# A change to a kernel

A Trainium2 kernel in raw Bass. Each change is traced through the code before it is run; then its result is given, and at the end why.

## The inputs

From the reference program:

~~~python
D_MODEL = 1024
BATCH = 1
SEQ = 512
DEPTH = 2
HEAD_DIM = 64
ROPE_THETA = 10000.0
Q_BLOCK = 128
A_HEADS = 8
A_KV_HEADS = 2
A_WINDOW = 128
B_HEADS = 4
IDX_HEADS = 4
IDX_DIM = 64
IDX_TOPK_MAX = 256
IDX_W_SCALE = (IDX_HEADS * IDX_DIM) ** -0.5
C_HEADS = 4
C_NOPE = 64
C_ROPE = 32
C_V = 64
C_Q_RANK = 256
C_KV_RANK = 128
A_Q = A_HEADS * HEAD_DIM
A_KV = A_KV_HEADS * HEAD_DIM
B_Q = B_HEADS * HEAD_DIM
B_KV = HEAD_DIM
IDX_Q = IDX_HEADS * IDX_DIM
IN_SPLITS = (A_Q, A_KV, A_KV, B_Q, B_KV, B_KV, IDX_Q, IDX_DIM, IDX_HEADS, C_Q_RANK, C_KV_RANK, C_ROPE)
IN_COLS = A_Q + 2 * A_KV + B_Q + 2 * B_KV + IDX_Q + IDX_DIM + IDX_HEADS + C_Q_RANK + C_KV_RANK + C_ROPE
MIX_WIDTH = A_HEADS * HEAD_DIM + B_HEADS * HEAD_DIM + C_HEADS * C_V
N_EXPERTS = 16
N_GROUPS = 4
EXPERTS_PER_GROUP = N_EXPERTS // N_GROUPS
TOP_K = 2
D_EXPERT = 256
DEEPNORM_ALPHA = (2 * DEPTH) ** 0.25
DEEPNORM_BETA = (8 * DEPTH) ** -0.25
LN_EPS = 1e-5
RMS_EPS = 1e-6
N_A_LAYERS = DEPTH // 2
def setup_inputs(seed=0):
    out = dict(first_inputs(seed))
    for name, value in second_inputs(seed + 1).items():
        if name != "x":
            out[name + "_2"] = value
    return out
def setup_inputs(seed=0):
    import zlib
    import numpy as np
    out = dict(_drawn_inputs(seed))
    spreads = {}
    factors = {'attn_sinks': 6.903, 'c_q_norm_g': 8.0, 'c_kv_norm_g': 8.0}
    for name, (base, spread) in spreads.items():
        noise = np.random.default_rng([zlib.crc32(name.encode()), seed]).standard_normal(out[name].shape)
        drawn = base * np.exp(spread * noise) if base else spread * noise
        out[name] = __import__('jax').numpy.asarray(drawn.astype(out[name].dtype))
    for name, factor in factors.items():
        out[name] = (out[name] * factor).astype(out[name].dtype)
    return out
~~~

## The kernel

This version passes the check below. Parts that the changes do not touch are left out, as marked.

~~~python
from contextlib import ExitStack
import numpy as np
import concourse.bass as bass
from concourse import mybir
F32, F32R, I32 = mybir.dt.float32, mybir.dt.float32r, mybir.dt.int32
ALU = mybir.AluOpType
ACT = mybir.ActivationFunctionType
AX = mybir.AxisListType
P, T, D, L = 128, 512, 1024, 2
KD = D // P
NT = T // P
HD = 64
# ... lines 13 to 15 left out
E, TOKG = 16, 4
RING = 2
SLOT = 12 * P + 32
GK = 11
# ... lines 20 to 22 left out
J_ROPE, N_ROPE, J_UP, J_OUT, N_JOBS = 6, 11, 17, 18, 18 + 8 + 96
# ... lines 24 to 27 left out
W_FULL, W_KR, W_VA, W_VB, W_UP, W_DOWN = KD * P, KD * 64, KD * P, KD * 68, 12 * P, GK * P
TWO_PI = (6.28125, 0.0019350051879882812, 3.019916050561733e-07)
PI_BELOW = 3.1415925
def build_program(nc, a, out):
    gates_dram = nc.dram_tensor("gates_scratch", (E, T), F32, kind="Internal").ap()
    keys_dram = [nc.dram_tensor(f"keys_scratch_{n}", (P, KD * T), F32R, kind="Internal").ap() for n in ("hi", "lo")]
    with ExitStack() as ctx:
        cursor = [(nc.sbuf_base + 63) // 64 * 64]
        def sb(name, shape, dt=F32):
            size = int(np.prod(shape[1:])) * 4
            t = nc.alloc_sbuf_tensor_at(name, shape, dt, offset=cursor[0])
            cursor[0] += (size + 31) // 32 * 32
            assert cursor[0] <= nc.sbuf_usable_end, name
            return t
        def flat(t):
            return t[:, :, :].rearrange("p k t -> p (k t)")
        def one(ap, i):
            return ap[bass.ds(i, 1)].rearrange("a p n -> (a p) n")
        x = sb("x", [P, KD, T])
        xs_hi, xs_lo = sb("xs_hi", [P, KD, T], F32R), sb("xs_lo", [P, KD, T], F32R)
# ... lines 48 to 53 stand in the diff
        small = sb("small", [P, 64])
        ngain = sb("ngain", [P, 13, KD])
        col = sb("attn_cols", [P, 4, 8])
        region0 = cursor[0]
# ... lines 58 to 76 left out
        gb, sg, hh = sb("gate_bcast", [P, T]), sb("silu", [P, T]), sb("hidden", [P, T])
# ... lines 78 to 82 left out
        u0, uw = sb("pool_u", [P, 16 + T]), sb("pool_sum", [P, 2, 16 + T])
# ... lines 84 to 86 left out
        dtab = sb("d_tab", [P, 2, T])
        dcol = sb("d_cols", [P, 2])
        dq, dv = sb("d_heads", [P, 6, T]), sb("d_v", [P, NT, 384])
# ... lines 90 to 95 left out
        yd = sb("y_dilated", [P, KD, T])
        ps = ctx.enter_context(nc.psum_tensor("ps", [P, 8, T], F32))
        STAT, RB, MB = 2, 3, 4
        sem = lambda name: ctx.enter_context(nc.semaphore(name))
        const_landed, layer_landed, late_landed = sem("const_landed"), sem("layer_landed"), sem("late_landed")
        mask_landed = sem("mask_landed")
# ... lines 102 to 104 left out
        acc_full = sem("acc_full")
        acc_free = [sem(f"acc_free{b}") for b in range(RING)]
        consts_made = sem("consts_made")
        tile_ready, xs_hi_done, xs_ready = sem("tile_ready"), sem("xs_hi_done"), sem("xs_ready")
        sq_ready, sq_used = sem("squares_ready"), sem("squares_used")
        x_new, x_landed = sem("x_new"), sem("x_landed")
        stat_in, stat_full, rstd_ready, rb_full = sem("stat_in"), sem("stat_full"), sem("rstd_ready"), sem("rb_full")
        rot_ready = sem("rot_ready")
        act_copied, heads_ready, qc_ready = sem("act_copied"), sem("heads_ready"), sem("qc_ready")
        kr_ready, kr_copied = sem("kr_ready"), sem("kr_copied")
        c_tile, c_hi_done, c_ready = sem("c_tile"), sem("c_hi_done"), sem("c_ready")
        v_evacuated, v_turned = sem("v_evacuated"), sem("v_turned")
        logits_copied, logits_full = sem("logits_copied"), sem("logits_full")
        ix_full, ix_relu, ix_used = sem("ix_full"), sem("ix_relu"), sem("ix_used")
        s_full, masked, p_exp, p_norm = sem("s_full"), sem("masked"), sem("p_exp"), sem("p_norm")
        pt_full, pt_copied = sem("pt_full"), sem("pt_copied")
        o_full, o_hi_done, o_split = sem("o_full"), sem("o_hi_done"), sem("o_split")
        h_ready, c_copied, wr_hi_done = sem("h_ready"), sem("c_copied"), sem("w_router_hi")
# ... lines 123 to 128 stand in the diff
        hk_stored, hk_landed, pos_landed = sem("hk_stored"), sem("hk_landed"), sem("pos_landed")
        k_hi_done, k_ready = sem("k_hi_done"), sem("k_ready")
        tab_in, tab_done = sem("tab_in"), sem("tab_done")
        y_final, out_stored = sem("y_final"), sem("out_stored")
        JL, AL = N_JOBS // 2, N_ACC // 2
        SECOND = ["ffn0", "pool", "ffn1", "ffn2", "dilated", "ffn3"]
        PAIRS = {"f": 30, "p": 12, "d": 24}
        JS = {n: L * JL + sum(PAIRS[m[0]] for m in SECOND[:i]) for i, n in enumerate(SECOND)}
        AS = {n: L * AL + JS[n] - L * JL for n in SECOND}
        FILL = {"ffn0": 5, "pool": 6, "pool_out": 7, "ffn1": 8, "ffn2": 9, "dilated": 10, "ffn3": 11}
        NORM = {n: 6 + i for i, n in enumerate(
            ["ffn0", "ffn0_out", "pool", "pool_out", "ffn1", "ffn1_out", "ffn2", "ffn2_out",
             "dilated", "dilated_out", "ffn3", "ffn3_out"])}
        SQ = {n: 8 * (i - 6) + 32 for n, i in NORM.items()}
        X_NEW = {"ffn0": None, "pool": 0, "ffn1": 8, "ffn2": 16, "dilated": 24, "ffn3": 32}
        GAIN = {"ffn0": 0, "ffn0_out": 1, "pool": 2, "pool_out": 3, "ffn1": 4, "ffn1_out": 5, "ffn2": 6,
                "ffn2_out": 7, "dilated": 8, "dilated_out": 9, "ffn3": 10, "ffn3_out": 11, "keys": 12}
        COPIES = 12
        def units():
            for t in range(4):
                for h in range(2):
                    for qt in range(NT):
                        r, k0 = slice(64 * h, 64 * h + 64), max(qt - 1, 0)
                        yield dict(q=heads[r, t, qt * P:qt * P + P], keys=[(heads[r, 4, k0 * P:qt * P + P], 0)],
                                   W=(qt - k0 + 1) * P, mask=mask_a[:, (0 if qt else P):2 * P], scale=0.125,
                                   sink=4 * h + t, v=[va[:, b, 64 * h:64 * h + 64] for b in range(k0, qt + 1)],
                                   row=64 * h, tile=t, at=qt * P)
            for h in range(4):
                for qt in range(NT):
                    yield dict(q=qc[0:96, h, qt * P:qt * P + P], keys=[(kc[0:96, h, 0:qt * P + P], 0)],
                               W=(qt + 1) * P, mask=mask_c[:, (3 - qt) * P:T], scale=96 ** -0.5, sink=None,
                               v=[vc[:, b, 64 * h:64 * h + 64] for b in range(qt + 1)],
                               row=64 * (h % 2), tile=6 + h // 2, at=qt * P)
            for h in range(4):
                for qt in range(NT):
                    r = slice(64 * (h % 2), 64 * (h % 2) + 64)
                    yield dict(q=heads[r, 5 + h // 2, qt * P:qt * P + P], keys=[(heads[r, 7, 0:qt * P + P], 0)],
                               W=(qt + 1) * P, mask=maskb[:, qt, 0:(qt + 1) * P], scale=0.125, sink=None,
                               v=[vb[:, b, 0:64] for b in range(qt + 1)],
                               row=64 * (h % 2), tile=4 + h // 2, at=qt * P)
        def units_d():
            for h in range(2):
                r = slice(64 * h, 64 * h + 64)
                for c in range(4):
                    cols = slice(c * P, c * P + P)
                    yield dict(q=[dq[r, g, cols] for g in range(3)],
                               keys=[(dq[r, 3, :], 0), (dq[r, 4, cols], T), (dq[r, 5, cols], T + P)],
                               W=T + 2 * P, mask=c, scale=0.125, sink=None,
# ... lines 177 to 179 left out
        def by_class(t, ordered=False):
            return t.rearrange("p (c i) -> p c i", c=4) if ordered else t.rearrange("p (i c) -> p c i", c=4)
# ... lines 182 to 185 left out
        DEEP = dict(ring=4, scores=3, exps=2, mix=1, o_hi=2, o_lo=3, banks=(2, 3, 0, 1))
# ... lines 187 to 257 left out
                    def pair(p):
                        with sp.Fori(1, 3) as i:
                            for s in range(2):
                                load(j + p * 5 + i, s, W_FULL, one(a["d_qk"], p * 6 + 2 * i + s))
                        with sp.Fori(0, 2) as i:
                            for s in range(2):
                                load(j + p * 5 + 3 + i, s, KD * 96, one(a["d_v"], p * 4 + 2 * i + s))
# ... lines 265 to 277 left out
        def _(pool):
# ... lines 279 to 297 left out
            for t, d in ((hs_hi, keys_dram[0]), (hs_lo, keys_dram[1])):
                pool.dma_start(d, t[:, GK - KD:GK, :].rearrange("p k t -> p (k t)")).then_inc(hk_stored, 16)
# ... lines 300 to 303 left out
            hold(pool, place_free, L + 3)
            pool.dma_start(flat(mask_d), a["mask_d"]).then_inc(mask_landed, 16)
        @block.tensor
        def _(pe):
            def three(o, lh, ll, rh, rl_, start, stop):
                pe.matmul(o, lh, rh, start=start, stop=False)
                pe.matmul(o, lh, rl_, start=False, stop=False)
                return pe.matmul(o, ll, rh, start=False, stop=stop)
# ... lines 312 to 325 stand in the diff
                    last = pe.transpose(ps[:, bank, t * N:t * N + N], rot[0:N, b, t * P:t * P + P], ident[0:N, 0:N])
                last.then_inc(v_turned, 1)
            def stats(n, tables):
                pe.wait_ge(stat_in, n + 1)
                for i, t in enumerate(tables):
                    for q in range(NT):
                        last = pe.matmul(ps[:, STAT, 4 * i + q:4 * i + q + 1], t[:, q * P:q * P + P], ones[:, 0:1],
                                         start=True, stop=True)
                last.then_inc(stat_full, 1)
            def add_stats(n0, m, values=None):
                pe.wait_ge(sq_ready, n0 + m + 1)
                for q in range(NT):
                    at = slice(q * P, q * P + P)
                    if values is not None:
                        pe.matmul(ps[:, STAT, 0:8], values[:, m, at], pick[:, 8 * q + 32:8 * q + 40],
                                  start=m == 0 and q == 0, stop=False)
# ... lines 342 to 350 stand in the diff
                        tile_job(m)
                    if m >= 2:
                        add_stats(n0, m - 2, values)
            def spread(n, banks):
                pe.wait_ge(rstd_ready, n + 1)
                for i, b in enumerate(banks):
                    for q in range(NT):
                        last = pe.matmul(ps[:, b, q * P:q * P + P],
                                         small[:, 4 * i + q:4 * i + q + 1].to_broadcast([P, P]), ident[:, :],
                                         start=True, stop=True)
                last.then_inc(rb_full, 1)
            def scores(un, n, F):
                b = F["banks"][n % len(F["banks"])]
                q = un["q"] if isinstance(un["q"], list) else [un["q"]]
                for i, (k, at) in enumerate(un["keys"]):
                    w = k.shape[-1]
                    last = pe.matmul(ps[:, b + at // T, at % T:at % T + w], q[i], k, start=True, stop=True)
                last.then_inc(s_full, 1)
            def transposes(un, n, c0, probs, bank, ring):
                pe.wait_ge(p_norm, c0 + n + 1)
                for i in range(un["W"] // P):
                    last = pe.transpose(ps[:, bank + i // 4, (i % 4) * P:(i % 4) * P + P], probs[:, n % ring, i * P:i * P + P],
                                        ident[:, :])
                last.then_inc(pt_full, 1)
            def mix(un, n, c0, probs_t, o):
# ... lines 376 to 379 left out
                for i in range(nb):
                    last = pe.matmul(o, un["v"][i], probs_t[:, i * P:i * P + P], start=(i == 0), stop=(i == nb - 1))
                last.then_inc(o_full, 1)
            def attend(U, c0, F, probs, t_bank, probs_t, o_of):
                N = len(U)
# ... lines 385 to 401 left out
            with pe.Fori(0, L) as l:
# ... lines 403 to 458 left out
                for k in range(KD):
                    pe.wait_ge(xs_ready, l * 16 + 8 + k + 1)
                    last = three(ps[0:E, 1, :], wr_hi[:, k * E:k * E + E], wr_lo[:, k * E:k * E + E],
# ... lines 462 to 464 left out
                for t in range(NT):
                    last = pe.transpose(ps[:, STAT, t * E:t * E + E], gates_t[:, t * P:t * P + P], ident[0:E, 0:E])
# ... lines 467 to 473 left out
                for t in range(NT):
                    last = pe.transpose(ps[0:E, STAT, t * P:t * P + P], rt[:, 0, t * E:t * E + E], ident[:, :])
                last.then_inc(gt_full, 1)
                with pe.Fori(0, 3) as q:
                    with pe.Fori(1, 8) as i:
                        gate_up(q, i)
                    with pe.Fori(0, 4) as i:
                        for s in range(2):
                            job(jm + q * 12 + 8 + i, s, cm + q * 12 + 8 + i, s, hs_hi, hs_lo,
                                waits=(h_ready, l * 32 + q * 8) if s == 0 else None)
                    gate_up(q + 1, 0)
                with pe.Fori(1, 8) as i:
                    gate_up(3, i)
# ... lines 487 to 503 stand in the diff
                            for s in range(2):
                                job(j + 11 + i, s, c + 11 + i, s, hs_hi, hs_lo, K=GK, waits=h_tiles if s == 0 else None)
                with_stats(SQ[name + "_out"],
                           lambda m: job(j + 26 + m // 2, m % 2, c + 26 + m // 2, m % 2, hs_hi, hs_lo, K=GK,
                                         waits=h_tiles if m == 0 else None))
# ... lines 509 to 518 stand in the diff
                        job(j + 4 + g, s, c + 4 + g, s, po_hi[:, 2 * g:2 * g + 2, :], po_lo[:, 2 * g:2 * g + 2, :], K=2)
                with_stats(SQ["pool_out"], lambda m: job(j + 8 + m // 2, m % 2, c + 8 + m // 2, m % 2, xs_hi, xs_lo,
                                                         waits=(xs_ready, FILL["pool_out"] * 8) if m == 0 else None))
# ... lines 522 to 537 stand in the diff
                            if i == 3:
                                pe.wait_ge(act_copied, L * COPIES + p * 4 + 1)
                            turn(2 * L + p * 4 + i - 1, (i - 1) % 2, 96, 6 + (i - 1) % 2)
                    pe.wait_ge(act_copied, L * COPIES + p * 4 + 2)
                    turn(2 * L + p * 4 + 3, 1, 96, 7)
                    pe.wait_ge(heads_ready, L * N_ROPE + p * 6 + 6)
                    pe.wait_ge(act_copied, L * COPIES + p * 4 + 4)
# ... lines 545 to 550 stand in the diff
                spread(NORM["dilated_out"], [RB])
            dense("ffn0")
            pooling()
            dense("ffn1")
            dense("ffn2")
            dilated()
            dense("ffn3")
        @block.scalar
        def _(act):
            copy = lambda o, i: nc.scalar.activation(o, i, ACT.Copy)
            def split(jp, s, n, free_at=None):
                act.wait_ge(w_landed[s], 16 * jp + 16)
# ... lines 563 to 582 stand in the diff
                    act.wait_ge(tile_ready, 8 * f + m + 1)
                    for o in (x[:, m, :], xs_hi[:, m, :]):
                        last = nc.scalar.activation(o, norm_tile(m), ACT.Identity, bias=lng[:, g + 1, m:m + 1],
                                                    scale=lng[:, g, m:m + 1])
                    last.then_inc(xs_hi_done, 1)
            def rotate(c2, b, full):
                act.wait_ge(acc_full, c2 + 1)
                for h in range(4):
                    last = copy(rot[32 * h:32 * h + 32, b, :], ps[32 * (h ^ 1):32 * (h ^ 1) + 32, b, :])
                last.then_inc(rot_ready, 1)
            def exps(un, n, c0, probs, ring):
# ... lines 594 to 598 left out
                nc.scalar.activation(probs[:, b, 0:un["W"]], probs[:, b, 0:un["W"]], ACT.Exp, bias=col[:, b, 0:1],
                                     scale=-1.0, accum_out=col[:, b, 1:2]).then_inc(p_exp, 1)
            def attend(U, c0, F, probs, probs_t, t_bank, o_of, hi_of):
                N = len(U)
                for n in range(F["exps"]):
                    exps(U[n], n, c0, probs, F["ring"])
                for n in range(N + F["o_hi"]):
                    if n + F["exps"] < N:
                        exps(U[n + F["exps"]], n + F["exps"], c0, probs, F["ring"])
                    if n < N:
                        W = U[n]["W"]
# ... lines 610 to 613 left out
                        src = ps[:, tb, 0:W] if W <= T else ps[:, tb:tb + 2, :].rearrange("p b t -> p (b t)")[:, 0:W]
                        copy(probs_t(n)[:, 0:W], src).then_inc(pt_copied, 1)
                    m = n - F["o_hi"]
# ... lines 617 to 627 stand in the diff
                    for s in range(2):
                        split(j1 + i, s, n_w, 2 * (c1 + i) + s + 1)
                        act.wait_ge(acc_free[s], c1 + 2 + i)
                        square(n0 + 2 * i + s, s, Y[:, bass.ds(2 * i + s, 1), :])
                if n_next is not None:
                    split(j1 + 3, 0, n_next, 2 * (c1 + 3) + 1)
                for s in range(2):
                    act.wait_ge(acc_free[s], c1 + 5)
                    square(n0 + 6 + s, s, Y[:, 6 + s:7 + s, :])
                if n_next is not None:
# ... lines 638 to 645 left out
            with act.Fori(0, L) as l:
# ... lines 647 to 688 left out
                for n, (qt, h) in enumerate(IX):
# ... lines 690 to 692 left out
                    nc.scalar.activation(rl[:, n % 2, 0:(qt + 1) * P], ps[:, 2 + n % 2, 0:(qt + 1) * P], ACT.Relu,
                                         scale=1.0 / 16).then_inc(ix_relu, 1)
# ... lines 695 to 711 left out
                def gate_up(q):
                    with act.Fori(0, 8) as i:
                        silu_pair(jm + q * 12 + i, cm + q * 12 + i, l * 32 + q * 8 + i, W_FULL, W_FULL)
# ... lines 715 to 718 left out
                            split(jm + q * 12 + 9 + i, s, W_FULL, 2 * (cm + q * 12 + 8 + i) + s + 1)
                gate_up(3)
                down_squares(l * 16 + 8, jm + 45, cm + 44, W_FULL, W_FULL)
# ... lines 722 to 729 stand in the diff
                        nc.scalar.activation(dtab[:, i, :], dtab[:, i, :], ACT.Sin).then_inc(tab_done, 1)
                if name == "ffn2":
                    for m in range(KD):
                        act.wait_ge(hk_ready, m + 1)
                        copy(by_class(hs_hi[:, GK - KD + m, :], True), by_class(y[:, m, :])).then_inc(hk_hi_done, 1)
                act.preload_act_table(ACT.Silu)
# ... lines 736 to 743 stand in the diff
                                split(jg + 12 + i, s, W_DOWN, 2 * (c_g + 11 + i) + s + 1)
                        for s in range(2):
                            split(jg + 15, s, W_FULL, 2 * (c_g + 14) + s + 1)
# ... lines 747 to 754 stand in the diff
                act.wait_ge(c_tile, 3 * L + m + 1)
                copy(po_hi[:, m, :], tmp[:, m % 2, :]).then_inc(k_hi_done, 1)
            for m in range(8):
                n_w = 2 * P if m < 6 else W_FULL
                split(j + 5 + m // 2, m % 2, n_w, 2 * c + 8 + m + 1)
                act.wait_ge(tile_ready, 8 * FILL["pool_out"] + m + 1)
                copy(xs_hi[:, m, :], tmp[:, m % 2, :]).then_inc(xs_hi_done, 1)
            down_squares(SQ["pool_out"], j + 9, c + 8, W_FULL, W_FULL)
# ... lines 763 to 770 stand in the diff
                for i in range(6):
                    split(jp + 1 + i // 2, i % 2, W_FULL if i < 4 else KD * 96, 2 * cp + i + 1)
                    rotate(2 * cp + i, i % 2, True)
                for i in range(5):
                    if i < 4:
                        act.wait_ge(acc_full, 2 * cp + 7 + i)
                        copy(rot[0:96, i % 2, :], ps[0:96, i % 2, :]).then_inc(v_evacuated, 1)
                        act.drain().then_inc(acc_free[i % 2], 1)
                        split(jp + 4 + i // 2, i % 2, KD * 96 if i < 2 else W_FULL, 2 * cp + 7 + i)
                    if i >= 1:
                        act.wait_ge(v_turned, 2 * L + p * 4 + i)
                        copy(dv[:, :, 96 * (i - 1):96 * i],
                             ps[:, 6 + (i - 1) % 2, 0:384].rearrange("p (t n) -> p t n", t=4)).then_inc(act_copied, 1)
                attend(UD, L * UNITS + p * 8, WIDE, dprob, lambda n: dprobt[:, :], lambda n: 6,
                       lambda un, n: ps[un["row"]:un["row"] + 64, n % 2, 0:P],
                       lambda un: dm_hi[un["row"]:un["row"] + 64, bass.ds(p, 1), un["at"]:un["at"] + P])
            down_squares(SQ["dilated_out"], j + 21, c + 20, 4 * P, W_FULL, yd)
            dense("ffn3", last=True)
        @block.vector
        def _(v):
            V = nc.vector
            tt, ts, stt = V.tensor_tensor, V.tensor_scalar, V.scalar_tensor_tensor
# ... lines 793 to 809 stand in the diff
                    v.wait_ge(stat_full, n0 + 1)
                else:
                    v.wait_ge(sq_used, n0 + KD + 2)
# ... lines 813 to 862 left out
            def rope(a2, r, b, dst, cos, sin):
                v.wait_ge(acc_full, a2 + 1)
                v.wait_ge(rot_ready, r + 1)
                tt(dst, ps[:, b:b + 1, :], cos, ALU.mult)
                tt(tmp[:, b:b + 1, :], rot[:, b:b + 1, :], sin, ALU.mult).then_inc(acc_free[b], 1)
                v.drain()
                tt(dst, dst, tmp[:, b:b + 1, :], ALU.add).then_inc(heads_ready, 1)
# ... lines 870 to 877 left out
                V.tensor_tensor_reduce(probs[:, b, 0:W], src, m, -un["scale"], init, ALU.add, ALU.min,
                                       col[:, b, 0:1]).then_inc(masked, 1)
            def attend(U, c0, F, probs, o_of, hi_of, lo_of, between=None):
                N = len(U)
# ... lines 882 to 887 left out
                for n in range(N + F["o_lo"]):
# ... lines 889 to 902 left out
                    if n < N:
                        W = U[n]["W"]
# ... lines 905 to 925 left out
            def router():
# ... lines 927 to 962 left out
                V.tensor_reduce(total, rt[:, 6, :].rearrange("p (t e) -> p t e", e=E), AX.X, ALU.add)
                v.drain()
                V.reciprocal(inv, total)
# ... lines 966 to 976 stand in the diff
                    tt(hh[:, :], hh[:, :], gb[:, :], ALU.mult)
                    v.drain()
                    if last_of_gate:
                        v.drain().then_inc(gb_used, 1)
                h3 = hh[:, :].rearrange("p (a t) -> p a t", a=1)
                ts(hs_hi[:, bass.ds(k, 1), :], h3, 1.0, None, ALU.mult)
                v.drain()
                tt(hs_lo[:, bass.ds(k, 1), :], h3, hs_hi[:, bass.ds(k, 1), :].bitcast(F32), ALU.subtract).then_inc(h_ready, 1)
            v.sem_inc(w_split, RING)
            for b in range(RING):
                v.sem_inc(acc_free[b], 1)
# ... lines 988 to 999 left out
            with v.Fori(0, L) as l:
# ... lines 1001 to 1019 left out
                cos, sin = tabs[:, 0:1, :], tabs[:, 1:2, :]
# ... lines 1021 to 1088 left out
                def experts(q):
                    with v.Fori(0, 4) as e:
                        for f in range(2):
                            for s in range(2):
                                split(jm + q * 12 + 1 + 2 * e + f, s, W_FULL)
                            hidden(cm + q * 12 + 2 * e + f, l * 32 + q * 8 + 2 * e + f, 2 * e + f,
                                   gate=(l * 16 + q * 4 + e) * 16 + 16, last_of_gate=(f == 1))
# ... lines 1096 to 1098 left out
                        for s in range(2):
                            split(jm + q * 12 + 9 + i, s, W_FULL)
                            out_tile(cm + q * 12 + 8 + i, s, 2 * i + s, y, True)
                experts(3)
# ... lines 1103 to 1134 stand in the diff
                        keys_input()
                        gate_up(0, GK - KD)
                        v.wait_ge(hk_stored, 32)
# ... lines 1138 to 1146 stand in the diff
                    out_tiles(jg + 12, c_g + GK, W_DOWN, not (last and g == 1), y, g == 1)
                    if g == 0:
# ... lines 1149 to 1156 stand in the diff
                V.tensor_copy(turns, sum1[:, :].bitcast(I32))
                v.drain()
                ts(ang, turns, dcol[:, 0:1], None, ALU.mult)
                v.drain()
                for i, shift in ((0, 0.25), (1, 0.0)):
                    ts(turns, ang, 1.0 / (2 * np.pi), shift, ALU.mult, ALU.add)
                    v.drain()
                    ts(turns, turns, 12582912.0, None, ALU.add)
# ... lines 1165 to 1171 left out
                    if i == 0:
                        ts(o, o, float(np.pi / 2), None, ALU.add)
                        v.drain()
                    ts(o, o, PI_BELOW, -PI_BELOW, ALU.min, ALU.max).then_inc(tab_in, 1)
            def keys_input():
                for m in range(KD):
                    stt(y[:, m, :], x[:, m, :], ngain[:, GAIN["keys"], m:m + 1], ps[:, RB, :], ALU.mult, ALU.mult).then_inc(hk_ready, 1)
                for m in range(KD):
                    v.wait_ge(hk_hi_done, m + 1)
# ... lines 1181 to 1189 stand in the diff
            v.wait_ge(late_landed, 32)
            for m in range(KD):
                g = m // 2
# ... lines 1193 to 1199 stand in the diff
                for i in range(g + 1):
                    dst = uw[:, i % 2, :]
                    v.drain()
                    tt(dst[:, 16:16 + T], src[:, 16:16 + T], src[:, 16 - (1 << i):16 + T - (1 << i)], ALU.add)
                    src = dst
                v.drain()
                t = tmp[:, m % 2, :]
                stt(t, src[:, 16:16 + T], 1.0 / (2 << g), u0[:, 16:16 + T], ALU.mult, ALU.subtract)
# ... lines 1208 to 1210 left out
                tt(t[:, 0:16], t[:, 0:16], u0[:, 16:32], ALU.subtract).then_inc(c_tile, 1)
                v.wait_ge(k_hi_done, m + 1)
                v.drain()
                tt(po_lo[:, m, :], t, po_hi[:, m, :].bitcast(F32), ALU.subtract).then_inc(k_ready, 1)
            for m in range(KD):
                split(j + 5 + m // 2, m % 2, 2 * P if m < 6 else W_FULL)
                v.wait_ge(acc_full, 2 * c + 8 + m + 1)
                v.drain()
                ts(tmp[:, m % 2, :], ps[:, m % 2, :], pgain[:, m:m + 1], None, ALU.mult).then_inc(tile_ready, 1)
                v.wait_ge(xs_hi_done, 8 * FILL["pool_out"] + m + 1)
# ... lines 1221 to 1253 stand in the diff
def columns(w):
    return np.stack([tiles(w[:, i:i + P]) for i in range(0, w.shape[1], P)])
def rope_rows(rows, dim, positions):
    inv = (1.0 / (np.float32(10000.0) ** (np.arange(0, dim, 2, dtype=np.float32) / dim))).astype(np.float32)
# ... lines 1258 to 1289 left out
def lay_out(i):
# ... lines 1291 to 1297 left out
        pair = [aq[:, 64 * h:64 * h + 64] for t in range(4) for h in (t, 4 + t)]
# ... lines 1299 to 1324 left out
    F = i["ffn_w_gate_2"].shape[-1]
# ... lines 1326 to 1352 left out
~~~

## The check

Each version is built for the chip and then run in the instruction-level simulator with its race detector on. The run must end, and the outputs must be finite and agree with the reference within bounds. A version can fail by a data race, a semaphore race, a deadlock, NaN or inf, wrong values, a read of memory that it has not written, or a refusal by the build. The simulator fills memory that was never written with NaN and refuses most reads of bytes that still belong to an earlier tile. The race detector takes semaphore waits and drains, with what follows from them, as order. Queue order serves between TensorE's matmuls and transposes, except in the row-tile case below; on another engine it does not order a compute instruction's write after an earlier compute instruction's read, whatever the distance. It also counts as data races, when nothing orders them, two engines on one PSUM bank and 32-partition quadrant, reads included; two matmuls from different row tiles of one tiling mode into one bank and quadrant; and two Pool instructions in which different Q7 cores both read or both write the same 16 partitions, the cores being counted from each operand's start partition. A wait on an engine's compute instruction covers its earlier compute instructions. Most reads of SBUF or PSUM bytes last written under another tensor's name are refused, padding included.

## Change 1, to the kernel above

~~~diff
--- before.py
+++ after.py
@@ -48,6 +48,7 @@
         stage = sb("w_stage", [P, RING, SLOT])
         w_hi, w_lo = sb("w_hi", [P, RING, SLOT], F32R), sb("w_lo", [P, RING, SLOT], F32R)
         sum1, sum2, sq = sb("sum1", [P, T]), sb("sum2", [P, T]), sb("squares", [P, 2, T])
+        rstd = sb("rstd", [P, T])
         tmp, rot = sb("tmp", [P, 2, T]), sb("rotated", [P, 2, T])
         ident, ones = sb("ident", [P, P]), sb("ones", [P, 1])
         pick = sb("pick", [P, 64])
@@ -123,6 +124,7 @@
         wr_ready, r_tanh, gates_ready = sem("w_router_ready"), sem("router_tanh"), sem("gates_ready")
         gt_full, gt_copied, gates_stored = sem("gates_t_full"), sem("gates_t_copied"), sem("gates_stored")
         gb_landed, gb_used = sem("gate_landed"), sem("gate_used")
+        gate_scaled = sem("gate_scaled")
         sg_ready, sg_used = sem("silu_ready"), sem("silu_used")
         place_free = sem("place_free")
         hk_ready, hk_hi_done, hk_split = sem("hk_ready"), sem("hk_hi_done"), sem("hk_split")
@@ -312,14 +314,17 @@
             def begin(jp, s, ap, b):
                 pe.wait_ge(w_split, 2 * jp + s + 1 + RING)
                 pe.wait_ge(acc_free[b], ap + 1)
-            def job(jp, s, ap, b, hi, lo, K=KD, M=P, waits=None):
+            def job(jp, s, ap, b, hi, lo, K=KD, M=P, waits=None, behind=None):
                 begin(jp, s, ap, b)
                 for k in range(K):
                     if waits is not None:
                         pe.wait_ge(waits[0], waits[1] + k + 1)
                     last = three(ps[0:M, b, :], w_hi[:, s, k * M:k * M + M], w_lo[:, s, k * M:k * M + M],
                                  hi[:, k, :], lo[:, k, :], k == 0, k == K - 1)
-                last.then_inc(acc_full, 1)
+                    if k == K - 1:
+                        last.then_inc(acc_full, 1)
+                    if behind is not None:
+                        behind(k)
             def turn(n, b, N, bank):
                 pe.wait_ge(v_evacuated, n + 1)
                 for t in range(NT):
@@ -342,9 +347,6 @@
                     last = pe.matmul(ps[:, STAT, 0:8], sq[:, m % 2, at], pick[:, 8 * q:8 * q + 8],
                                      start=m == 0 and q == 0 and values is None, stop=m == KD - 1 and q == NT - 1)
                 last.then_inc(sq_used, 1)
-            def all_stats(n0):
-                for m in range(KD):
-                    add_stats(n0, m)
             def with_stats(n0, tile_job, values=None):
                 for m in range(KD + 2):
                     if m < KD:
@@ -487,17 +489,21 @@
                 with_stats(l * 16 + 8, lambda m: job(jm + 44 + m // 2, m % 2, cm + 44 + m // 2, m % 2, hs_hi, hs_lo,
                                                      waits=(h_ready, l * 32 + 24) if m == 0 else None), y)
                 spread(3 * l + 2, [RB, MB])
-            def start(name):
-                all_stats(SQ[name])
-                spread(NORM[name], [RB])
+            def first_jobs(name, j, c):
+                def sums(k):
+                    if k >= 1:
+                        add_stats(SQ[name], k - 1)
+                    if k == KD - 1:
+                        add_stats(SQ[name], k)
+                job(j, 0, c, 0, xs_hi, xs_lo, waits=(xs_ready, FILL[name] * 8), behind=sums)
+                job(j, 1, c, 1, xs_hi, xs_lo, behind=lambda k: spread(NORM[name], [RB]) if k == 5 else None)
             def dense(name):
                 j, c, n = JS[name], AS[name], int(name[3])
-                start(name)
-                ready = (xs_ready, FILL[name] * 8)
+                first_jobs(name, j, c)
                 for g in range(2):
-                    with pe.Fori(0, GK) as i:
+                    with pe.Fori(1 - g, GK) as i:
                         for s in range(2):
-                            job(j + 15 * g + i, s, c + 15 * g + i, s, xs_hi, xs_lo, waits=ready if g + s == 0 else None)
+                            job(j + 15 * g + i, s, c + 15 * g + i, s, xs_hi, xs_lo)
                     h_tiles = (h_ready, 64 + n * 22 + g * GK)
                     if g == 0:
                         with pe.Fori(0, 4) as i:
@@ -509,10 +515,10 @@
                 spread(NORM[name + "_out"], [RB])
             def pooling():
                 j, c = JS["pool"], AS["pool"]
-                start("pool")
-                with pe.Fori(0, 4) as i:
+                first_jobs("pool", j, c)
+                with pe.Fori(1, 4) as i:
                     for s in range(2):
-                        job(j + i, s, c + i, s, xs_hi, xs_lo, waits=(xs_ready, FILL["pool"] * 8) if s == 0 else None)
+                        job(j + i, s, c + i, s, xs_hi, xs_lo)
                 for g in range(4):
                     pe.wait_ge(k_ready, 2 * g + 2)
                     for s in range(2):
@@ -522,16 +528,18 @@
                 spread(NORM["pool_out"], [RB])
             def dilated():
                 j, c = JS["dilated"], AS["dilated"]
-                start("dilated")
-                with pe.Fori(0, 4) as p:
+                def pair(p, first):
                     jp, cp = j + p * 5, c + p * 5
                     pe.wait_ge(o_split, L * UNITS + p * 8)
                     for i in range(6):
+                        if first and i < 2:
+                            if i == 0:
+                                first_jobs("dilated", j, c)
+                            continue
                         hi, lo = (xs_hi, xs_lo) if i < 3 else (ks_hi, ks_lo)
                         if i == 3:
                             pe.wait_ge(hk_landed, 32)
-                        job(jp + i // 2, i % 2, cp + i // 2, i % 2, hi, lo,
-                            waits=(xs_ready, FILL["dilated"] * 8) if i == 0 else None)
+                        job(jp + i // 2, i % 2, cp + i // 2, i % 2, hi, lo)
                     for i in range(4):
                         job(jp + 3 + i // 2, i % 2, cp + 3 + i // 2, i % 2, ks_hi, ks_lo, M=96)
                         if i >= 1:
@@ -545,6 +553,9 @@
                     c0 = L * UNITS + p * 8
                     attend(UD, c0, WIDE, dprob, lambda n: 6, lambda n: dprobt[:, :],
                            lambda un, n: ps[un["row"]:un["row"] + 64, n % 2, 0:P])
+                pair(0, True)
+                with pe.Fori(1, 4) as p:
+                    pair(p, False)
                 pe.wait_ge(o_split, L * UNITS + 32)
                 with_stats(SQ["dilated_out"],
                            lambda m: job(j + 20 + m // 2, m % 2, c + 20 + m // 2, m % 2, dm_hi, dm_lo, K=4))
@@ -563,20 +574,17 @@
                 if free_at is not None:
                     act.wait_ge(acc_full, free_at)
                 copy(w_hi[:, s, 0:n], stage[:, s, 0:n]).then_inc(w_hi_done, 1)
-            def fill(f, src=None, perm=False):
-                for m in range(KD):
-                    act.wait_ge(tile_ready, 8 * f + m + 1)
-                    s_, d = (tmp[:, m % 2, :] if src is None else src(m)), xs_hi[:, m, :]
-                    if perm:
-                        s_, d = by_class(s_), by_class(d, True)
-                    copy(d, s_).then_inc(xs_hi_done, 1)
             def square(n, s, t):
                 act.wait_ge(sq_used, n + 1)
                 nc.scalar.activation(sq[:, s:s + 1, :], t, ACT.Square).then_inc(sq_ready, 1)
-            def squares_of_x(name):
+            def take_x(name):
                 for m in range(KD):
                     if X_NEW[name] is not None:
                         act.wait_ge(x_new, X_NEW[name] + m + 1)
+                    t, hi = x[:, m, :], xs_hi[:, m, :]
+                    if name == "dilated":
+                        t, hi = by_class(t), by_class(hi, True)
+                    nc.scalar.activation(hi, t, ACT.Identity, scale=ngain[:, GAIN[name], m:m + 1]).then_inc(xs_hi_done, 1)
                     square(SQ[name] + m, m % 2, x[:, m:m + 1, :])
             def layer_norm(f, g):
                 for m in range(KD):
@@ -617,11 +625,15 @@
                     if m >= 0:
                         act.wait_ge(o_full, c0 + m + 1)
                         copy(hi_of(U[m]), o_of(U[m], m)).then_inc(o_hi_done, 1)
-            def silu_pair(jp, ap, n, s0, s1):
+            def silu_pair(jp, ap, n, s0, s1, scaled=None):
                 split(jp + 1, 0, s0, 2 * ap + 1)
-                act.wait_ge(sg_used, n + 1)
-                nc.scalar.activation(sg[:, :], ps[:, 0, :], ACT.Silu).then_inc(sg_ready, 1)
-                act.drain().then_inc(acc_free[0], 1)
+                if scaled is not None:
+                    act.wait_ge(gate_scaled, scaled + 1)
+                    nc.scalar.activation(sg[:, :], tmp[:, 0, :], ACT.Silu).then_inc(sg_ready, 1)
+                else:
+                    act.wait_ge(sg_used, n + 1)
+                    nc.scalar.activation(sg[:, :], ps[:, 0, :], ACT.Silu).then_inc(sg_ready, 1)
+                    act.drain().then_inc(acc_free[0], 1)
                 split(jp + 1, 1, s1, 2 * ap + 2)
             def down_squares(n0, j1, c1, n_w, n_next, Y=y):
                 with act.Fori(0, 3) as i:
@@ -722,8 +734,7 @@
                 layer_norm(2 * l + 2, 2)
             def dense(name, last=False):
                 j, c, n = JS[name], AS[name], int(name[3])
-                squares_of_x(name)
-                fill(FILL[name])
+                take_x(name)
                 if name == "ffn0":
                     for i in range(2):
                         act.wait_ge(tab_in, i + 1)
@@ -736,8 +747,8 @@
                 for g in range(2):
                     jg, c_g, n_g = j + 15 * g, c + 15 * g, 64 + 22 * n + GK * g
                     with act.Fori(0, GK - 1) as i:
-                        silu_pair(jg + i, c_g + i, n_g + i, W_FULL, W_FULL)
-                    silu_pair(jg + 10, c_g + 10, n_g + 10, W_DOWN, W_DOWN)
+                        silu_pair(jg + i, c_g + i, n_g + i, W_FULL, W_FULL, n_g - 64 + i)
+                    silu_pair(jg + 10, c_g + 10, n_g + 10, W_DOWN, W_DOWN, n_g - 64 + 10)
                     if g == 0:
                         with act.Fori(0, 3) as i:
                             for s in range(2):
@@ -747,8 +758,7 @@
                 down_squares(SQ[name + "_out"], j + 27, c + 26, W_DOWN, None if last else W_FULL)
             dense("ffn0")
             j, c = JS["pool"], AS["pool"]
-            squares_of_x("pool")
-            fill(FILL["pool"])
+            take_x("pool")
             for m in range(8):
                 n_w = W_FULL if m < 6 else 2 * P
                 split(j + 1 + m // 2, m % 2, n_w, 2 * c + m + 1)
@@ -763,8 +773,7 @@
             dense("ffn1")
             dense("ffn2")
             j, c = JS["dilated"], AS["dilated"]
-            squares_of_x("dilated")
-            fill(FILL["dilated"], perm=True)
+            take_x("dilated")
             act.preload_act_table(ACT.Exp)
             with act.Fori(0, 4) as p:
                 jp, cp = j + p * 5, c + p * 5
@@ -793,17 +802,6 @@
             def split(jp, s, n):
                 v.wait_ge(w_hi_done, 2 * jp + s + 1)
                 tt(w_lo[:, s, 0:n], stage[:, s, 0:n], w_hi[:, s, 0:n].bitcast(F32), ALU.subtract).then_inc(w_split, 1)
-            def fill(f, make, src=None, perm=False):
-                for m in range(KD + 1):
-                    if m < KD:
-                        make(m)
-                    if m >= 1:
-                        v.wait_ge(xs_hi_done, 8 * f + m)
-                        s_, hi, lo = (tmp[:, (m - 1) % 2, :] if src is None else src(m - 1)), xs_hi[:, m - 1, :], xs_lo[:, m - 1, :]
-                        if perm:
-                            s_, hi, lo = (s_.rearrange("p (i c) -> p c i", c=4), hi.rearrange("p (c i) -> p c i", c=4),
-                                          lo.rearrange("p (c i) -> p c i", c=4))
-                        tt(lo, s_, hi.bitcast(F32), ALU.subtract).then_inc(xs_ready, 1)
             def norm_columns(n, kind, n0, half=False):
                 if kind == "c":
                     v.drain().then_inc(stat_in, 1)
@@ -966,11 +964,22 @@
                 v.drain()
                 tt(rt[:, 0, :].rearrange("p (t e) -> p t e", e=E), rt[:, 6, :].rearrange("p (t e) -> p t e", e=E),
                    inv.unsqueeze(2).to_broadcast([P, NT, E]), ALU.mult).then_inc(gates_ready, 1)
-            def hidden(ap, n, k, gate=None, last_of_gate=False):
-                v.drain()
-                v.wait_ge(sg_ready, n + 1)
-                v.wait_ge(acc_full, 2 * ap + 2)
-                tt(hh[:, :], sg[:, :], ps[:, 1, :], ALU.mult).then_inc(acc_free[1], 1)
+            def scale_gate(ap):
+                v.wait_ge(acc_full, 2 * ap + 1)
+                tt(tmp[:, 0, :], ps[:, 0, :], rstd[:, :], ALU.mult).then_inc(acc_free[0], 1)
+                v.drain().then_inc(gate_scaled, 1)
+            def hidden(ap, n, k, gate=None, last_of_gate=False, scaled=False):
+                v.drain()
+                if scaled:
+                    v.wait_ge(acc_full, 2 * ap + 2)
+                    tt(hh[:, :], ps[:, 1, :], rstd[:, :], ALU.mult).then_inc(acc_free[1], 1)
+                    v.drain()
+                    v.wait_ge(sg_ready, n + 1)
+                    tt(hh[:, :], sg[:, :], hh[:, :], ALU.mult)
+                else:
+                    v.wait_ge(sg_ready, n + 1)
+                    v.wait_ge(acc_full, 2 * ap + 2)
+                    tt(hh[:, :], sg[:, :], ps[:, 1, :], ALU.mult).then_inc(acc_free[1], 1)
                 v.drain().then_inc(sg_used, 1)
                 if gate is not None:
                     v.wait_ge(gb_landed, gate)
@@ -1103,32 +1112,39 @@
                 out_tiles(jm + 45, cm + 44, W_FULL, True, y, True)
                 layer_norm(3 * l + 2, 2 * l + 2, y, l * 16 + 8, lambda: split(jm + 48, 1, W_FULL))
                 v.drain().then_inc(place_free, 1)
-            def rms_fill(name, perm=False):
-                def make(m):
-                    v.drain()
-                    stt(tmp[:, m % 2, :], x[:, m, :], ngain[:, GAIN[name], m:m + 1], ps[:, RB, :], ALU.mult, ALU.mult)\
-                        .then_inc(tile_ready, 1)
+            def low_part(name, m):
+                v.wait_ge(xs_hi_done, 8 * FILL[name] + m + 1)
+                t, hi, lo = x[:, m, :], xs_hi[:, m, :].bitcast(F32), xs_lo[:, m, :]
+                if name == "dilated":
+                    t, hi, lo = by_class(t), by_class(hi, True), by_class(lo, True)
+                stt(lo, t, ngain[:, GAIN[name], m:m + 1], hi, ALU.mult, ALU.subtract).then_inc(xs_ready, 1)
+            def statistics(name):
                 norm(NORM[name], "rms", SQ[name])
-                fill(FILL[name], make, perm=perm)
-            def residual(name, t, half, meanwhile, done=x_new):
+                V.tensor_copy(rstd[:, :], ps[:, RB, :])
+                v.drain()
+            def residual(name, t, half, meanwhile, after):
                 norm(NORM[name], "rms", SQ[name], half, meanwhile)
-                for m in range(KD + 1):
+                for m in range(KD + (3 if after else 1)):
                     if m < KD:
                         stt(tmp[:, m % 2, :], t[:, m, :], ngain[:, GAIN[name], m:m + 1], ps[:, RB, :], ALU.mult, ALU.mult)
-                    if m >= 1:
-                        tt(x[:, m - 1, :], x[:, m - 1, :], tmp[:, (m - 1) % 2, :], ALU.add).then_inc(done, 1)
-                    v.drain()
-            def dense(name, last=False):
+                    if 1 <= m <= KD:
+                        tt(x[:, m - 1, :], x[:, m - 1, :], tmp[:, (m - 1) % 2, :], ALU.add).then_inc(x_new if after else y_final, 1)
+                    if after and m >= 3:
+                        low_part(after, m - 3)
+                    v.drain()
+                if after:
+                    statistics(after)
+            def dense(name, after, last=False):
                 j, c, n = JS[name], AS[name], int(name[3])
-                rms_fill(name)
                 for g in range(2):
                     jg, c_g = j + 15 * g, c + 15 * g
                     n_g = 64 + 22 * n + GK * g
                     def gate_up(i0, i1):
                         with v.Fori(i0, i1) as i:
-                            for s in range(2):
-                                split(jg + 1 + i, s, W_FULL)
-                            hidden(c_g + i, n_g + i, i)
+                            split(jg + 1 + i, 0, W_FULL)
+                            scale_gate(c_g + i)
+                            split(jg + 1 + i, 1, W_FULL)
+                            hidden(c_g + i, n_g + i, i, scaled=True)
                     if name == "ffn0" and g == 0:
                         angles()
                     if name == "ffn2" and g == 0:
@@ -1138,9 +1154,10 @@
                         gate_up(GK - KD, GK - 1)
                     else:
                         gate_up(0, GK - 1)
-                    for s in range(2):
-                        split(jg + GK, s, W_DOWN)
-                    hidden(c_g + GK - 1, n_g + GK - 1, GK - 1)
+                    split(jg + GK, 0, W_DOWN)
+                    scale_gate(c_g + GK - 1)
+                    split(jg + GK, 1, W_DOWN)
+                    hidden(c_g + GK - 1, n_g + GK - 1, GK - 1, scaled=True)
                     if name == "ffn0" and g == 0:
                         v.wait_ge(tab_done, 2)
                         ts(dtab[:, 1, :], dtab[:, 1, :], dcol[:, 1:2], None, ALU.mult)
@@ -1149,8 +1166,7 @@
                         split(jg + 15, 1, W_FULL)
                 if name == "ffn0":
                     v.drain().then_inc(place_free, 1)
-                residual(name + "_out", y, True, None if last else lambda: split(j + 30, 1, W_FULL),
-                         y_final if last else x_new)
+                residual(name + "_out", y, True, None if last else lambda: split(j + 30, 1, W_FULL), after)
             def angles():
                 v.wait_ge(pos_landed, 32)
                 ang, turns = sum2[:, :], sq[:, 0, :]
@@ -1181,9 +1197,11 @@
                     k = GK - KD + m
                     tt(by_class(hs_lo[:, k, :], True), by_class(y[:, m, :]), by_class(hs_hi[:, k, :], True).bitcast(F32),
                        ALU.subtract).then_inc(hk_split, 1)
-            dense("ffn0")
+            for m in range(KD):
+                low_part("ffn0", m)
+            statistics("ffn0")
+            dense("ffn0", "pool")
             j, c = JS["pool"], AS["pool"]
-            rms_fill("pool")
             V.memset(u0[:, 0:16], 0.0)
             V.memset(uw[:, 0, 0:16], 0.0)
             V.memset(uw[:, 1, 0:16], 0.0)
@@ -1193,7 +1211,7 @@
                 split(j + 1 + m // 2, m % 2, W_FULL if m < 6 else 2 * P)
                 v.wait_ge(acc_full, 2 * c + m + 1)
                 v.drain()
-                V.tensor_copy(u0[:, 16:16 + T], ps[:, m % 2, :]).then_inc(acc_free[m % 2], 1)
+                tt(u0[:, 16:16 + T], ps[:, m % 2, :], rstd[:, :], ALU.mult).then_inc(acc_free[m % 2], 1)
                 if m >= 2:
                     v.wait_ge(k_hi_done, m - 1)
                 src = u0
@@ -1221,33 +1239,38 @@
                 v.sem_inc(acc_free[m % 2], 1)
                 tt(xs_lo[:, m, :], tmp[:, m % 2, :], xs_hi[:, m, :].bitcast(F32), ALU.subtract).then_inc(xs_ready, 1)
             out_tiles(j + 9, c + 8, W_FULL, True, y, False)
-            residual("pool_out", y, False, lambda: split(j + 12, 1, W_FULL))
-            dense("ffn1")
-            dense("ffn2")
+            residual("pool_out", y, False, lambda: split(j + 12, 1, W_FULL), "ffn1")
+            dense("ffn1", "ffn2")
             j, c = JS["dilated"], AS["dilated"]
+            dense("ffn2", "dilated")
             v.drain().then_inc(place_free, 1)
-            rms_fill("dilated", perm=True)
             cos, sin = dtab[:, 0:1, :], dtab[:, 1:2, :]
-            v.wait_ge(mask_landed, 16)
-            with v.Fori(0, 4) as p:
+            q_tab = [t[:, :].rearrange("p (a t) -> p a t", a=1) for t in (sum1, sum2)]
+            for i in range(2):
+                tt(by_class((sum1, sum2)[i][:, :], True), by_class(dtab[:, i, :], True), by_class(ps[:, RB, :]), ALU.mult)
+            v.drain()
+            def pair(p):
                 jp, cp = j + p * 5, c + p * 5
                 for i in range(6):
                     split(jp + 1 + i // 2, i % 2, W_FULL if i < 4 else KD * 96)
-                    rope(2 * cp + i, L * N_ROPE + p * 6 + i, i % 2, dq[:, i:i + 1, :], cos, sin)
+                    rope(2 * cp + i, L * N_ROPE + p * 6 + i, i % 2, dq[:, i:i + 1, :], *(q_tab if i < 3 else (cos, sin)))
                 for i in range(2):
                     split(jp + 4, i, KD * 96)
                 for i in range(2):
                     split(jp + 5, i, W_FULL)
+                v.wait_ge(mask_landed, 16)
                 attend(UD, L * UNITS + p * 8, WIDE, dprob, lambda un, n: ps[un["row"]:un["row"] + 64, n % 2, 0:P],
                        lambda un: dm_hi[un["row"]:un["row"] + 64, bass.ds(p, 1), un["at"]:un["at"] + P],
                        lambda un: dm_lo[un["row"]:un["row"] + 64, bass.ds(p, 1), un["at"]:un["at"] + P])
+            with v.Fori(0, 4) as p:
+                pair(p)
             def back_in_order(ap, s, m, Y, add):
                 v.wait_ge(acc_full, 2 * ap + s + 1)
                 ts(Y[:, bass.ds(m, 1), :].rearrange("p a (i c) -> p a c i", c=4),
                    ps[:, s:s + 1, :].rearrange("p a (c i) -> p a c i", c=4), 1.0, None, ALU.mult).then_inc(acc_free[s], 1)
             out_tiles(j + 21, c + 20, 4 * P, True, yd, False, back_in_order)
-            residual("dilated_out", yd, False, lambda: split(j + 24, 1, W_FULL))
-            dense("ffn3", last=True)
+            residual("dilated_out", yd, False, lambda: split(j + 24, 1, W_FULL), "ffn3")
+            dense("ffn3", None, last=True)
 def tiles(w):
     k = w.shape[0] // P
     return w.reshape(k, P, -1).transpose(1, 0, 2).reshape(P, -1)
~~~

### Trace

1. Inventory, in diff order.
- `rstd` [P,T]: +2 KiB per partition. New semaphore `gate_scaled`.
- PE: `job` gains `behind`; `all_stats` and `start` go; `first_jobs` places `add_stats` (bank 2) and `spread` (RB, bank 3) inside the first two jobs (banks 0, 1).
- PE loops: `dense` g=0 starts at 1, `pooling` at 1; `dilated` becomes `pair(0, True)` plus `Fori(1, 4)`.
- ACT: `fill` and `squares_of_x` become `take_x` (gain only, into `xs_hi`, then square). `silu_pair` may wait on `gate_scaled` and read `tmp[:, 0, :]`.
- DVE: `fill` and `rms_fill` go; `low_part`, `statistics` and `scale_gate` come. `hidden` gains `scaled`; `residual` overlaps the low parts.
- Pool section scales `u0` by `rstd`; dilated folds RB into `sum1`/`sum2` as rope tables; the `mask_landed` wait moves before `attend`.

2. Space: 2 KiB of growth; the total cannot be formed because allocations are left out.

3. Can `first_jobs` stall against `take_x`? ACT's `square(SQ+m)` waits `sq_used` ≥ SQ+m+1. The DVE wait `n0 + KD + 2` shows two initial credits, so square m needs the sums of m-2.
- PE issues `add_stats(k-1)` after contraction step k. Square 2 therefore needs step 1, which needs `xs_ready` from `low_part(1)`, which needs `xs_hi_done` of tile 1. ACT issued that before square 1.
- Middle, m=5: it needs the sums of 3, after step 4, hence `low_part(4)`; ACT has written tile 4 already.
- Last: step 7 does sums 6 and 7; square 7 needs only sums 5, issued after step 6. No cycle.

4. Do the interleaved matmuls spoil an accumulation group? Banks 0 and 1 hold the jobs, 2 the sums, 3 the spread. By the Trainium skill's PSUM page a `first_mm` clears bits only in its own 2 KiB bank, so the groups stay apart.

5. `spread` at k==5 of the second job waits `rstd_ready`. DVE reaches `norm` after its eight low parts and needs `sq_used`, supplied by the first job. The weights for both first jobs are split earlier, in `out_tiles` and in the `meanwhile` lambdas such as `split(j + 30, 1, W_FULL)`. DVE then reads RB through `norm`. Satisfied.

6. `scale_gate`: `tt(tmp[:, 0, :], ps[:, 0, :], rstd[:, :], ALU.mult)` has one PSUM input, which is legal. Is `tmp` overwritten while ACT reads it? `hidden` waits `sg_ready` n+1 before the next trip's `scale_gate`, so the Silu has finished.
- Is `sg` overwritten early, now that the `sg_used` wait is gone? `gate_scaled` comes from a drain after the previous `hidden`, whose own drain follows its read of `sg`. Indices `n_g - 64 + i` run 0..10, 11..21, 22.. and on to 87, one increment each.
- `hh` in place: a drain separates the two multiplies.

7. Removed blocks and their semaphores. DVE `rms_fill.make` did `.then_inc(tile_ready, 1)`, eight times each for ffn0, pool, ffn1, ffn2, dilated and ffn3. ACT `fill` waited on it at `8 * f + m + 1`. Both are gone. `xs_hi_done` and `xs_ready` keep eight per fill through `take_x` and `low_part`. Does any other wait still count `tile_ready` by fill number?

8. Yes. The pool section on ACT, unchanged, has `act.wait_ge(tile_ready, 8 * FILL["pool_out"] + m + 1)` with FILL 7: it needs 57 at m=0. Its producer is `ts(tmp[:, m % 2, :], ps[:, m % 2, :], pgain[:, m:m + 1], ...).then_inc(tile_ready, 1)`.
- Old count: 40 stands after fill 4, ffn0 gives 48, pool 56, and pool_out's first tile 57. The wait was tight.
- New count: `low_part` increments only `xs_ready`; `statistics` increments nothing of this name. ffn0 and pool add 0, so the first pool_out tile makes 41.

9. Could left-out code supply a surplus of 16? Unchanged lines supplied the same before. A surplus would then have let ACT copy `tmp` before the multiply wrote it, a race in the passing version. The numbering `8 * f` in `layer_norm` agrees with 40 after fill 4. The diff adds no `tile_ready` increment, and `FILL` is not edited.

10. Follow the stop. ACT sits at `tile_ready` ≥ 57. DVE at m=0 increments to 41, then does `v.wait_ge(xs_hi_done, 8 * FILL["pool_out"] + m + 1)`, also 57; that count is 56 (fills 0..6) and the 57th comes from the ACT copy behind the blocked wait. PE waits in pool_out for `xs_ready`, which follows. All three stand for ever.

11. Is an earlier failure met? ffn0 has no `x_new` wait, so can `take_x` overwrite `xs_hi` while DVE forms the layer norm's low parts? The DVE body of `layer_norm` is left out, so that cannot be settled. By tile 3 the `sq_used` chain passes through `low_part("ffn0", 1)`, behind the whole norm and its drain. ACT's last `tile_ready` wait in `layer_norm` also stands before `take_x`. No printed line shows a race. Whether left-out code still calls the deleted `fill` cannot be seen either.

12. Remaining places. `residual` runs to m=10; `low_part(m-3)` reads `x` written two drains earlier. Dilated: RB is natural order, `dtab` class order, and `by_class` matches them; only i<3 uses the scaled tables, keys being normalised already. `place_free` is raised after the `spread` in PE's second dilated job, and these first jobs do not wait for what it frees. These close.

13. Weighing: the stranded `tile_ready` count is certain on every schedule, and is met in the pool section before ffn1. Nothing printed fails sooner. The forecast is a hang.

Verdict before the run: it deadlocks (chance of passing: 3 in 100).

### Result

The version deadlocked.

~~~text
DeadlockException: Deadlock detected!
simulate(): machine quiescent with 18 timeline(s) still parked — deadlock:
  Core 0: DVE waits for ACT, ACT waits for DVE.
  The program has branches, so an instruction said to be still to come may never run.
  Core 0: DVE is stuck at I-13492 (EventSemaphore, just before kernel.py:1240): xs_hi_done (Sem113) is 56 and must be >= 57. ACT I-9731 (Activation, kernel.py:571) would add 1, but ACT is stuck at it; 39 more instructions would add to it.
  Core 0: ACT is stuck at I-9731 (Activation, kernel.py:571): tile_ready (Sem112) is 41 and must be >= 57. DVE I-13498 (TensorScalarPtr, kernel.py:1237) would add 1, but comes 4 instructions after I-13492, where DVE is stuck; 6 more in
~~~

## Trying a fix

Step 8 found it: ACT's parked wait is `tile_ready` 41 against 57, and DVE's `xs_hi_done` 56 against 57 is step 10's circle. The first pool_out tile must be awaited at 41, after the 40 that stand after fill 4, so ACT's base becomes `FILL["ffn0"]`.

~~~diff
--- before.py
+++ after.py
@@ -768,5 +768,5 @@
                 n_w = 2 * P if m < 6 else W_FULL
                 split(j + 5 + m // 2, m % 2, n_w, 2 * c + 8 + m + 1)
-                act.wait_ge(tile_ready, 8 * FILL["pool_out"] + m + 1)
+                act.wait_ge(tile_ready, 8 * FILL["ffn0"] + m + 1)
                 copy(xs_hi[:, m, :], tmp[:, m % 2, :]).then_inc(xs_hi_done, 1)
             down_squares(SQ["pool_out"], j + 9, c + 8, W_FULL, W_FULL)
~~~

ACT now waits for 41 to 48, exactly what the eight pool_out multiplies supply, and its copies carry `xs_hi_done` from 56 to 64, as DVE and the later fills expect. No printed wait on `tile_ready` follows. No memory is added. The remaining risk is a fault not reached before: the dilated section, where `sum1` and `sum2` hold the query tables across left-out code, and the permuted `take_x`. Passing is more likely than not. Chance of passing: 77 in 100.

The patched version passed the check.

The patched version passed, though it was not run on a chip, so the pool section and the dilated section after it run to their end. The patch cures the fault: ACT still waits for each pool_out tile, at the counts that its multiplies produce, and no order is added. It gives up no overlap and no part of change 1. The pass covers the change as a whole; no hunk was tested alone.

## Why change 1 failed

The rule comes from the code: a semaphore wait must name a count that its remaining producers can reach. Before the change the ffn0 and pool fills added the 16 increments that the pool_out numbering includes. A chip would be harmed too: the Trainium skill's page on debugging hangs names unsatisfiable semaphore waits as a cause of hangs. Not run on a chip.

The trace in hindsight. The forecast of the trace was right. Steps 7 and 8 decided it, and both hold: the removed `tile_ready` increments were listed, then the pool section's wait, which still counts the deleted fills, was found. The `layer_norm` wait is also numbered by fill, but comes earlier and is met.

Step 9 argued from the wait's tightness about left-out producers; the count in the message shows no surplus. Step 10 is right about ACT and DVE but places PE wrongly. DVE's `v.sem_inc(acc_free[m % 2], 1)` comes after its blocked wait on `xs_hi_done`, so bank 0 is not freed after the first job of the `g` loop in `pooling`. PE therefore stands at `pe.wait_ge(acc_free[b], ap + 1)` in that loop's job with `g` 1 and `s` 0, before it reaches the pool_out jobs and their wait on `xs_ready`. The circle of ACT and DVE is the same. Step 11 left open an early `xs_hi` overwrite and a leftover call of `fill`, both resting on left-out lines. The patched version differs from the failing one in one wait only, so neither stops the check. Step 2 formed no space total; the build succeeded.

To carry over. When a change removes code that increments a semaphore, list every wait still counted on it, later sections included, and recompute each threshold from the increments that remain; two semaphores once advanced in step may no longer share one numbering.
